# A change to a kernel

A Trainium2 kernel in Tile. Each change is traced through the code before it is run; then its result is given, and at the end why.

## The inputs

From the reference program:

~~~python
D_MODEL = 1024
BATCH = 1
SEQ = 512
DEPTH = 1
GRID_W = 64
N_HEADS = 8
HEAD_DIM = 64
ATTN_WIDTH = N_HEADS * HEAD_DIM
CONV_WIDTH = D_MODEL // 2
CONV_K = 3
WIN_ROWS_MAX = 8
WIN_COLS = 16
Q_COL_BLOCK = 16
KEY_COL_SPAN = 32
D_FF = 4 * D_MODEL
EPS = 1e-6
NEG_INF = -1e30
PROJ_SPLITS = [ATTN_WIDTH, ATTN_WIDTH, ATTN_WIDTH, CONV_WIDTH, CONV_WIDTH, CONV_WIDTH, D_MODEL]
PROJ_WIDTH = 3 * ATTN_WIDTH + 3 * CONV_WIDTH + 2 * D_MODEL
DEPTH_2 = 2
N_A_LAYERS = DEPTH_2 // 2
N_B_LAYERS = DEPTH_2 - N_A_LAYERS
D_FF_2 = 2816
RMS_EPS = 1e-6
RWKV_HEAD = 64
RWKV_HEADS = D_MODEL // RWKV_HEAD
DECAY_LORA = 64
AAA_LORA = 64
GATE_LORA = 128
GN_EPS = 64e-5
ATT_HEAD = 64
Q_HEADS = D_MODEL // ATT_HEAD
KV_HEADS = 4
GROUP = Q_HEADS // KV_HEADS
WINDOW = 128
BLOCK = 128
KV_WIDTH = KV_HEADS * ATT_HEAD
MASK_VALUE = -1e30
_drawn_inputs = setup_inputs
def setup_inputs(seed=0):
    out = dict(first_inputs(seed))
    for name, value in second_inputs(seed + 1).items():
        if name != "x":
            out[name + "_2"] = value
    return out
def setup_inputs(seed=0):
    import zlib
    import numpy as np
    out = dict(_drawn_inputs(seed))
    spreads = {}
    factors = {'q_norm_g': 8.0,
     'k_norm_g': 8.0,
     'rwkv_w1_2': 8.0,
     'rwkv_w2_2': 8.0,
     'rwkv_gn_b_2': 3.492,
     'attn_b_q_2': 8.0}
    for name, (base, spread) in spreads.items():
        noise = np.random.default_rng([zlib.crc32(name.encode()), seed]).standard_normal(out[name].shape)
        drawn = base * np.exp(spread * noise) if base else spread * noise
        out[name] = __import__('jax').numpy.asarray(drawn.astype(out[name].dtype))
    for name, factor in factors.items():
        out[name] = (out[name] * factor).astype(out[name].dtype)
    return out
~~~

## The kernel

This version passes the check below. Parts that the changes do not touch are left out, as marked.

~~~python
import bisect
import heapq
import math
from contextlib import ExitStack
import numpy as np
import concourse.bass as bass
import concourse.tile as tile
from concourse import mybir
from concourse._compat import with_exitstack
F32 = mybir.dt.float32
F32R = mybir.dt.float32r
I32 = mybir.dt.int32
# ... lines 13 to 16 left out
P = 128
T = 512
D = 1024
DC = D // P
NEG = -1e30
NA = 54
# ... lines 23 to 34 left out
C_ID, C_ONES, C_BONES, C_UBLK, C_MA, C_SWA, C_SEL = 0, 128, 256, 384, 512, 640, 896
# ... lines 36 to 41 left out
    def place(self, ready, dur):
        s, e = self.s, self.e
        i, t = bisect.bisect_right(e, ready), ready
        if i < len(s) and s[i] <= t:
            t, i = e[i], i + 1
        first, begin = i, t
        while i < len(s) and s[i] - t < dur:
            dur -= s[i] - t
            t, i = e[i], i + 1
        t += dur
        end = t
        if i > first or (first > 0 and e[first - 1] >= begin):
            if first > 0 and e[first - 1] >= begin:
                first -= 1
                begin = s[first]
            end = max(t, e[i - 1])
        s[first:i] = [begin]
        e[first:i] = [end]
        return t
class _Emit:
# ... lines 62 to 66 left out
        self.lanes = {k: _Lane() for k in ("act", "vt", "gp", "hw", "dma")}
        self.w, self.r, self.slot, self.ring, self.banks = {}, {}, {}, {}, []
# ... lines 69 to 77 left out
    def ready(self, aps):
        return max((self.w.get(k, 0.0) for ap in aps for k in self.keys(ap)), default=0.0)
# ... lines 80 to 94 left out
        self.slot[name] = t
        for k in self.keys(ap):
            self.w[k] = t
    def gate(self, outs, t):
        return max([t] + [self.seq.get(ap.tensor.tag, 0.0) for ap in outs if self.is_new(ap)])
    @staticmethod
    def is_dram(ap):
        return ap.space == bass.MemoryType.DRAM
    def is_new(self, ap):
        return not self.is_dram(ap) and ap.tensor.name not in self.begun
    def begin(self, outs, t):
        for ap in outs:
            if self.is_new(ap):
                self.begun.add(ap.tensor.name)
                self.seq[ap.tensor.tag] = max(self.seq.get(ap.tensor.tag, 0.0), t)
    def done(self, outs, aps, t, lat):
        for ap in aps:
            n = ap.tensor.name
# ... lines 113 to 119 stand in the diff
            n *= d
        if eng == "act":
            dur = 0.16 + n / 1400.0
        elif eng == "gp":
# ... lines 124 to 127 left out
        t = self.lanes[eng].place(self.gate(outs, self.ready(outs + ins)), dur)
        self.begin(outs, t - dur)
        self.done(outs, outs + ins, t, 0.1)
    def dma(self, out, in_):
# ... lines 132 to 138 stand in the diff
    def pe(self, out, ins, dur):
# ... lines 140 to 146 left out
    def spawn(self, gen, delay=0.0):
        handle = {"done": False}
        self.n += 1
        heapq.heappush(self.q, (self.now + delay, self.n, gen, handle))
        return handle
    def _one(self):
        due, _, gen, handle = heapq.heappop(self.q)
# ... lines 154 to 178 left out
        self.em, self.eng, self.name = em, eng, name
# ... lines 180 to 193 left out
def tile_net(ctx: ExitStack, tc: tile.TileContext, a: dict, out: bass.AP, dbg=None, stop=None):
# ... lines 195 to 197 left out
    apool = ctx.enter_context(tc.tile_pool(name="apool", bufs=NA))
    wpool = ctx.enter_context(tc.tile_pool(name="wpool", bufs=5))
# ... lines 200 to 202 left out
    dram = ctx.enter_context(tc.tile_pool(name="dram", bufs=1, space=bass.MemoryType.DRAM))
    uid = [0]
# ... lines 205 to 212 stand in the diff
        return hpool.tile([P, 256], F32, tag="h", name=nm("h"))
    def PS():
        t_ = psum.tile([P, T], F32, tag="m", name=nm("m"))
        em.new(t_, "m")
        return t_
# ... lines 218 to 220 left out
    em = _Emit()
    vt, gp, act = _Engine(em, nc.vector, "vt"), _Engine(em, nc.gpsimd, "gp"), _Engine(em, nc.scalar, "act")
    dma = _Engine(em, nc.sync, "sync").dma_start
    MUL, ADD, SUB, MAX = ALU.mult, ALU.add, ALU.subtract, ALU.max
    HALF = (slice(0, 256), slice(256, 512))
    FULL = slice(0, 512)
# ... lines 227 to 229 left out
    ident = cst[:, C_ID : C_ID + 128]
# ... lines 231 to 236 left out
    def V(name, i=0):
        c = _VEC[name] + i
        return vec[:, c : c + 1]
    def mm(out_, lhsT, rhs, start=True, stop=True):
        nc.tensor.matmul(out_, lhsT=lhsT, rhs=rhs, start=start, stop=stop)
        n = 1
        for d in rhs.shape[1:]:
            n *= d
        m = lhsT.shape[-1]
        em.pe(out_, [lhsT, rhs], 0.0025 + (n if rhs.dtype == F32R else max(n, m) * (3 if m == 64 else 4)) / 2400.0)
# ... lines 247 to 253 left out
    def tt(eng, out_, in0, in1, op):
        eng.tensor_tensor(out=out_, in0=in0, in1=in1, op=op)
    def copy(out_, in_, scale=None):
        if scale is None:
            act.activation(out=out_, in_=in_, func=AF.Copy)
        else:
            act.activation(out=out_, in_=in_, func=AF.Copy, scale=scale)
    def wload(src, n, rows=P, eng=None):
        raw = wpool.tile([P, 1024], F32, tag="wr", name=nm("wr"), bufs=3)
        hi = wpool.tile([P, 1024], F32R, tag="wh", name=nm("wh"))
        lo = wpool.tile([P, 1024], F32R, tag="wl", name=nm("wl"))
        for t_, tag in ((raw, "wr"), (hi, "wh"), (lo, "wl")):
            em.new(t_, tag)
        dma(out=raw[:rows, :n], in_=src)
        copy(hi[:rows, :n], raw[:rows, :n])
        tt(eng or vt, lo[:rows, :n], raw[:rows, :n], hi[:rows, :n].bitcast(F32), SUB)
        return hi, lo
    def split_into(pair, src, cols=FULL, scale=None, eng=None):
        hi, lo = pair[0][:, cols], pair[1][:, cols]
# ... lines 273 to 283 left out
    def gemm(ps, w, n, ks, xs, cols=FULL, first=None, last=None, eng=None):
        first, last = ks[0] if first is None else first, ks[1] - 1 if last is None else last
        hi, lo = wload(w[n, :, ks[0] * 128 : ks[1] * 128], (ks[1] - ks[0]) * 128, eng=eng)
# ... lines 287 to 293 left out
        for hf in range(2):
# ... lines 295 to 314 left out
        vt.tensor_scalar(out=y.bitcast(I32), in0=v.bitcast(I32), scalar1=1, scalar2=None, op0=ALU.logical_shift_right)
        vt.tensor_scalar(out=y.bitcast(I32), in0=y.bitcast(I32), scalar1=-1.0, scalar2=float(0x5F3759DF), op0=MUL, op1=ADD)
        for _ in range(3):
# ... lines 318 to 320 left out
    class Stat:
# ... lines 322 to 326 left out
        def add(self, src, cols=FULL, eng=None):
            hs = [hf for hf in range(2) if cols in (FULL, HALF[hf])]
            if self.first[hs[0]]:
                act.activation(out=self.acc[:, cols], in_=src, func=AF.Square)
                for hf in hs:
                    self.first[hf] = False
            else:
# ... lines 334 to 339 stand in the diff
            ps = PS()
            for j in (2 * hf, 2 * hf + 1):
                mm(ps[:, j : j + 1], self.acc[:, j * 128 : (j + 1) * 128], onecol)
            y, v, t_ = self.s[:, 0:4][:, b], self.s[:, 4:8][:, b], self.s[:, 8:12][:, b]
            if self.pre is None:
                vt.tensor_scalar(out=v, in0=ps[:, b], scalar1=1.0 / D, scalar2=self.eps, op0=MUL, op1=ADD)
            else:
                pre = self.pre[:, b]
                vt.scalar_tensor_tensor(out=v, in0=ps[:, b], scalar=1.0 / D, in1=pre, op0=MUL, op1=MUL)
                tt(vt, v, v, pre, MUL)
                vt.tensor_scalar(out=v, in0=v, scalar1=self.eps, scalar2=None, op0=ADD)
            rsqrt_(y, v, t_)
            if self.pre is not None or self.post is not None:
                vt.scalar_tensor_tensor(out=y, in0=y, scalar=1.0 if self.post is None else self.post,
                                        in1=ones[:, 0:2] if self.pre is None else self.pre[:, b], op0=MUL, op1=MUL)
            if bcast:
                d = H()
                tt(vt, d.rearrange("p (j t) -> p j t", j=2), ident.unsqueeze(1).broadcast_to([P, 2, 128]),
                   y.unsqueeze(2).broadcast_to([P, 2, 128]), MUL)
                yield (d,)
                ps = PS()
                mm(ps[:, 0:256], ones, d)
                if self.rb is None:
                    self.rb = A()
                copy(self.rb[:, HALF[hf]], ps[:, 0:256])
            self.ready[hf] = True
# ... lines 366 to 386 left out
        t_ = A()
        dma(out=t_, in_=a["x"][:, c * T : (c + 1) * T])
# ... lines 389 to 396 left out
        st.add(x[c], eng=vt if c % 2 else gp)
    for hf in range(2):
# ... lines 399 to 411 left out
        f, tmp, v = s2[:, 0:32], s2[:, 32:64], ss[:, 0:32]
        v3, f3 = (t_.rearrange("p (j h) -> p j h", j=4) for t_ in (v, f))
        tt(vt, v3, v3, y1s[:, 0:4].unsqueeze(2).broadcast_to([P, 4, 8]), MUL)
        vt.tensor_scalar(out=v, in0=v, scalar1=1.0 / 64, scalar2=1e-6, op0=MUL, op1=ADD)
        rsqrt_(f, v, tmp)
        vt.scalar_tensor_tensor(out=f3, in0=f3, scalar=0.125 if part == 0 else 1.0,
                                in1=y1.unsqueeze(2).broadcast_to([P, 4, 8]), op0=MUL, op1=MUL)
# ... lines 419 to 439 left out
    dma(out=row, in_=a["row"])
# ... lines 441 to 444 left out
        t_ = A()
# ... lines 446 to 449 left out
        t_ = A()
        dma(out=t_[0:64, :], in_=vN[g // 2][64:128, :])
        dma(out=t_[64:128, :], in_=vN[g // 2 + 1][0:64, :])
# ... lines 453 to 495 left out
    with tc.tile_pool(name="bpool", bufs=3) as bias_p:
# ... lines 497 to 532 left out
        hi, lo = wload(a["w_br"][n], 1024)
# ... lines 534 to 540 left out
        mg.append(split(sg[0], eng=gp))
    h = []
    for c in range(DC):
        t_ = A()
        dma(out=t_, in_=a["x"][:, c * T : (c + 1) * T])
# ... lines 546 to 552 left out
        def add(self, c, cols=FULL):
            if self.xs:
                split_into(self.xs[c], h[c][:, cols], cols, V(self.gname, self.gidx + c))
            self.st.add(h[c][:, cols], cols)
            for hf in range(2):
                if cols in (FULL, HALF[hf]):
                    self.n[hf] += 1
                    if self.n[hf] == DC:
                        em.spawn(self.st.task(hf))
# ... lines 562 to 565 left out
        ps = PS()
# ... lines 567 to 571 left out
    for hf in range(2):
        cols = HALF[hf]
        for n, ps, (hi, lo) in zip(range(DC - 3, DC), pss, ws):
# ... lines 575 to 631 left out
    def post_norm(hf, o, so, gidx, on_h):
# ... lines 633 to 640 stand in the diff
                yield 0.0
# ... lines 642 to 645 left out
    def ffn(layer, i, en, on_h, perm=False):
# ... lines 647 to 650 left out
        st, so = en.st, None
        for lo_, hi_ in ((0, 8), (8, 16), (16, 22)):
            hid, waits = {}, []
            def hidden(j, pg, pu):
                hid[j] = pair()
                def fn():
                    s_ = A()
# ... lines 658 to 668 left out
                else:
                    waits.append(when(st.all, fn))
# ... lines 671 to 676 left out
            for j in js:
                if j >= 3:
                    em.until(lambda: all(w_["done"] for w_ in waits))
# ... lines 680 to 725 left out
    ffn(0, 0, en, en_r.add, perm=True)
# ... lines 727 to 731 left out
        dma(out=dst, in_=t_)
# ... lines 733 to 738 left out
        t_ = A()
        dma(out=t_, in_=src)
        return t_
    def fetch_q(d, q, j):
        t_ = A()
        dma(out=t_.rearrange("p (q t) -> p q t", q=4),
                          in_=d[j // 2][4 * q : 4 * q + 4, :, (j % 2) * 128 : (j % 2 + 1) * 128].rearrange("q p t -> p q t"))
# ... lines 746 to 751 stand in the diff
        vt.tensor_scalar(out=um[:, 0:48], in0=vec[:, _VEC["mu"] : _VEC["mu"] + 48], scalar1=-1.0, scalar2=1.0, op0=MUL, op1=ADD)
# ... lines 753 to 762 stand in the diff
            return gp if turn[0] % 2 else vt
        def mix_chunk(i, c, hf):
            t_ = H()
# ... lines 766 to 779 left out
            split_into((hi, lo), t_, HW, eng=vt if c % 3 == 2 else gp)
            return hi, lo
        def norm_task(hf):
            cols = HALF[hf]
# ... lines 784 to 789 stand in the diff
                cc = (c % 2) * 256
                uh[hf, c] = t_[:, cc : cc + 256]
                vt.scalar_tensor_tensor(out=uh[hf, c], in0=h[c][:, cols], scalar=V("norm_g", 16 + c),
                                        in1=en_r.st.rb[:, cols], op0=MUL, op1=MUL)
                dma(out=hsp[c, :, cols], in_=h[c][:, cols])
# ... lines 795 to 809 stand in the diff
        em.spawn(mix_task())
# ... lines 811 to 813 left out
        def token_major(w, i, last):
            pss = [PS() for _ in range(4)]
            ws = [wload(w[:, k0 * 512 : (k0 + 2) * 512], 1024, eng=alt()) for k0 in range(0, DC, 2)]
            for hf in range(2):
                for k in range(DC):
# ... lines 819 to 821 left out
                    for jj in range(2):
                        tb = slice(jj * 128, (jj + 1) * 128)
                        ps = pss[2 * hf + jj]
                        em.need(ps, xh[:, tb], xl[:, tb], hi[:, sl], lo[:, sl])
# ... lines 826 to 831 stand in the diff
            for k in range(DC):
                xh, xl = take(hf, i, k)
                sl = slice(k * m, (k + 1) * m)
# ... lines 835 to 840 stand in the diff
            kraw, kk, ss = [], [], S()
            for j in range(4):
                t_ = A()
                copy(t_, pss[j])
# ... lines 845 to 847 left out
                kk.append(q)
            for j in range(4):
# ... lines 850 to 855 stand in the diff
            vt.tensor_scalar(out=v, in0=v, scalar1=1e-24, scalar2=None, op0=MAX)
            rsqrt_(f, v, tmp)
            for j in range(4):
                t3 = kk[j].rearrange("p (h d) -> p h d", h=8)
                tt(vt, t3, t3, f[:, 8 * j : 8 * j + 8].unsqueeze(2).broadcast_to([P, 8, 64]), MUL)
                for dst, src in ((kd_, kraw), (kkd, kk)):
# ... lines 862 to 865 left out
# ... lines 866 to 871 stand in the diff
            act.activation(out=mid[0:64, :], in_=ps[0:64, HW], func=AF.Tanh)
            vt.memset(mid[64:65, :], 1.0)
            for q in range(2):
                w2 = A()
                dma(out=w2[0:65, :], in_=a["w2"][:, q * 512 : (q + 1) * 512])
                for jj in range(2):
# ... lines 878 to 884 left out
                    for c in range(4):
                        mm(pl[:, c * 128 : (c + 1) * 128], sig[:, c * 128 : (c + 1) * 128], ublk)
# ... lines 887 to 892 stand in the diff
            for n in range(DC):
                p2 = PS()
                yield (p2, hi, lo, mh, ml)
                sl = slice(n * 128, (n + 1) * 128)
                mm3(p2[:, HW], hi[0:rows, sl], lo[0:rows, sl], mh[0:rows, :], ml[0:rows, :], True, True)
                done_(n, p2)
        def a_task(hf, ps):
            x_ = A(F32R)
            mh, ml = x_[:, 0:256], x_[:, 256:512]
            copy(mh[0:64, :], ps[0:64, HW])
            tt(vt, ml[0:64, :], ps[0:64, HW], mh[0:64, :].bitcast(F32), SUB)
            def fin(n, p2):
                t_ = H()
# ... lines 906 to 911 stand in the diff
# ... lines 912 to 915 left out
            def fin(n, p2):
                t_ = H()
# ... lines 918 to 923 stand in the diff
            for j in range(4):
                t_ = A()
                copy(t_, pss[j])
                spill(vd[j // 2][(j % 2) * 128 : (j % 2 + 1) * 128, wh * 512 : (wh + 1) * 512], t_)
                vn.append(t_)
            for j in range(4):
# ... lines 930 to 933 left out
# ... lines 934 to 943 stand in the diff
            yield (kk, aa)
            b_, k2 = A(), aa
            vt.scalar_tensor_tensor(out=b_, in0=kk, scalar=-1.0, in1=aa, op0=MUL, op1=MUL)
            for p in range(4):
                ps_ = slice(p * 128, (p + 1) * 128)
# ... lines 949 to 954 stand in the diff
# ... lines 955 to 957 left out
            vt.tensor_copy(pc[:, 0:8].rearrange("p (q c) -> p q c", q=4),
# ... lines 959 to 973 stand in the diff
                    gp.tensor_copy(e4[pr, :, 0:1], tv(kk, pr, c, 0, 1))
                    ob, ok = (0, 64) if e == 0 else (64, 0)
# ... lines 976 to 991 stand in the diff
                    pa = PS()
                    yield (pa, bk, ee)
                    for p in range(4):
                        mm(pa[:, p * 128 : (p + 1) * 128], bk[pr, p * 128 : (p + 1) * 128], ee[pr, p * 128 : (p + 1) * 128])
                    p4 = pa.rearrange("p (q f) -> p q f", q=4)
                    copy(f4[pr, c], p4[pr, :, 0:64])
                    tt(vt, rb4[pr, c], p4[pr, :, 64:128], mA[pr, 64:128].unsqueeze(1).broadcast_to([64, 4, 64]), MUL)
                    tt(vt, ee.rearrange("p (q f) -> p q f", q=4)[qr], p4[qr], mA[qr].unsqueeze(1).broadcast_to([64, 4, 128]), MUL)
                pn = PS()
                for p in range(4):
# ... lines 1002 to 1095 stand in the diff
        zq = {}
        def gn_task(q, j, py):
            while ("g", j // 2) not in flags:
                yield 0.3
            bon, gg = fetch(bond[q, j]), fetch_q(gd, q, j)
            yn = A()
            y4 = yn.rearrange("p (q e d) -> p q e d", q=4, e=2)
            for e in range(2):
                copy(y4[:, :, e, :], py[e][:, 0:256].rearrange("p (q d) -> p q d", q=4))
            y3 = yn.rearrange("p (h d) -> p h d", h=8)
            s = S()
            mean, v, f, tmp = (s[:, 8 * i : 8 * i + 8] for i in range(4))
            vt.tensor_reduce(out=mean, in_=y3, axis=AX.X, op=ADD)
            vt.tensor_scalar(out=mean, in0=mean, scalar1=1.0 / 64, scalar2=None, op0=MUL)
            tt(gp, y3, y3, mean.unsqueeze(2).broadcast_to([P, 8, 64]), SUB)
# ... lines 1111 to 1116 left out
            pt = PS()
            yield (pt, yn)
            for p in range(4):
                transpose(pt[:, p * 128 : (p + 1) * 128], yn[:, p * 128 : (p + 1) * 128])
            y_ = A()
            for p in range(4):
                ps_ = slice(p * 128, (p + 1) * 128)
# ... lines 1124 to 1129 stand in the diff
                if key not in zq:
                    zq[key] = pair()
                src = y_[:, pp * 256 : (pp + 1) * 256].rearrange("p (q t) -> p q t", q=2)
# ... lines 1133 to 1138 stand in the diff
            def SV():
                return ipool.tile([P, T], F32, tag="sv", name=nm("sv"), bufs=7)
# ... lines 1141 to 1143 left out
            for c in range(8):
                j, par = c // 2, c % 2
# ... lines 1146 to 1155 left out
                ee = [E.pop((q, e, c)) for e in range(2)]
# ... lines 1157 to 1166 left out
                for p in range(4):
                    for e in range(2):
                        hr = slice(64 * e, 64 * e + 64)
                        mm(pu[hr, p * 64 : p * 64 + 64], TT[q, j][hr, (par * 4 + p) * 64 : (par * 4 + p + 1) * 64],
                           rr[hr, p * 64 : p * 64 + 64])
                for e in range(2):
                    hr = slice(64 * e, 64 * e + 64)
                    vt.tensor_copy(uv4[hr, :, e, :], pu[hr, 0:256].rearrange("p (q d) -> p q d", q=4))
                if par == 0:
                    py = [PS(), PS()]
                yield (uv,)
                if c < 7:
                    psn = PS()
                    for p in range(4):
                        for e in range(2):
                            mm(psn[64 * e : 64 * e + 64, p * 64 : p * 64 + 64], bkn[:, p * 128 + 64 * e : p * 128 + 64 * e + 64],
# ... lines 1183 to 1190 left out
                    sn4 = sv_next.rearrange("p (q e d) -> p q e d", q=4, e=2)
# ... lines 1192 to 1197 stand in the diff
                    hr = slice(64 * e, 64 * e + 64)
                    for p in range(4):
# ... lines 1200 to 1206 stand in the diff
        em.spawn(prep_task())
        for wh in range(2):
# ... lines 1209 to 1218 stand in the diff
            for hf in range(2):
                for k in range(DC):
                    xh, xl = take(hf, R_, k)
                    sl = slice(k * 128, (k + 1) * 128)
                    em.need(ps, hi[:, sl], lo[:, sl], xh, xl)
# ... lines 1224 to 1229 stand in the diff
                spill(rd[hf][n], t_[:, HALF[hf]])
            if n % 4 == 3:
                flags["r", n // 4] = True
        for hf in range(2):
            mixed[hf, R_] = None
        for q in range(2):
            em.spawn(scan_task(q))
        for wh in range(2):
# ... lines 1238 to 1244 stand in the diff
            xz = {k: tuple(t_[:, (k % 2) * 256 : (k % 2 + 1) * 256] for t_ in zq[hf, k // 2]) for k in range(DC)}
            if hf == 1:
                h = [A() for _ in range(DC)]
# ... lines 1248 to 1258 stand in the diff
        def __init__(self, *args):
            self.args, self.e = args, None
        def add(self, c, cols=FULL):
            if self.e is None:
                self.e = Entry(*self.args)
            self.e.add(c, cols)
# ... lines 1265 to 1273 left out
    with tc.tile_pool(name="ipool", bufs=1) as ipool:
# ... lines 1275 to 1304 left out
        t_ = A()
# ... lines 1306 to 1313 left out
        t_ = kvpool.tile([P, 256], F32, name=nm("vsh"))
        vt.scalar_tensor_tensor(out=t_, in0=vss[j][:, 0:256], scalar=en_kv.st.y[:, j : j + 1],
                                in1=row[:, R_BV : R_BV + 256], op0=MUL, op1=ADD)
# ... lines 1317 to 1326 left out
    vt.tensor_scalar(out=bq[:, 0:8], in0=vec[:, _VEC["b_q"] : _VEC["b_q"] + 8], scalar1=0.125, scalar2=None, op0=MUL)
# ... lines 1328 to 1381 left out
        ps = PS()
# ... lines 1383 to 1387 left out
    so = Stat()
    en = Entry("norm_g", 48 + 32)
    for hf in range(2):
        if hf == 1:
            em.until(lambda: att1["done"])
        cols = HALF[hf]
# ... lines 1394 to 1400 left out
        dma(out=out[:, c * T : (c + 1) * T][:, cols], in_=h[c][:, cols])
# ... lines 1402 to 1408 left out
    same = (i[:, None] // 64) == (i[None, :] // 64)
# ... lines 1410 to 1496 left out
def kernel(**inputs):
# ... lines 1498 to 1503 left out
    for name, arr in packed.items():
        arrays[f"in_{name}_dram"] = arr
        aps[name] = nc.dram_tensor(f"in_{name}_dram", arr.shape, F32, kind="ExternalInput").ap()
# ... lines 1507 to 1512 left out
~~~

## The check

Each version is built for the chip and then run in the instruction-level simulator with its race detector on. The run must end, and the outputs must be finite and agree with the reference within bounds. A version can fail by a data race, a semaphore race, a deadlock, NaN or inf, wrong values, a read of memory that it has not written, or a refusal by the build. The simulator fills memory that was never written with NaN and refuses most reads of bytes that still belong to an earlier tile. Tile gives a tile its slot at its first write; tiles of one tag take their slots in the order in which the code first writes them, while other ready work may be reordered; a deadlock over slots is found when the kernel is built.

## Change 1, to the kernel above

~~~diff
--- before.py
+++ after.py
@@ -113,7 +113,7 @@
             self.r[n] = max(self.r.get(n, 0.0), t)
         for ap in outs:
             for k in self.keys(ap):
-                self.w[k] = t + lat
+                self.w[k] = max(self.w.get(k, 0.0), t + lat) if self.is_dram(ap) else t + lat
     def op(self, eng, name, outs, ins):
         n = 1
         for d in (ins[0] if name == "tensor_reduce" else outs[0]).shape[1:]:
@@ -132,7 +132,7 @@
         n = 4
         for d in out.shape:
             n *= d
-        t = self.lanes["hw"].place(self.gate([out], self.ready([out, in_])), 0.46)
+        t = self.lanes["hw"].place(self.gate([out], self.ready([in_] if self.is_dram(out) else [out, in_])), 0.46)
         self.begin([out], t - 0.46)
         t = self.lanes["dma"].place(t + 0.6, n / 340e3 + 0.05)
         self.done([out], [out, in_], t, 1.4)
@@ -205,8 +205,14 @@
     def nm(s):
         uid[0] += 1
         return f"{s}{uid[0]}"
+    live = [0]
     def A(dt=F32):
+        live[0] += 1
         return apool.tile([P, T], dt, tag="a", name=nm("a"))
+    def free(n):
+        live[0] -= n
+    def room(n):
+        return live[0] + n <= NA
     def S():
         return spool.tile([P, 64], F32, tag="s", name=nm("s"))
     def H():
@@ -334,6 +340,7 @@
                 q = A()
                 act.activation(out=q[:, cols], in_=src, func=AF.Square)
                 tt(eng or gp, self.acc[:, cols], self.acc[:, cols], q[:, cols], ADD)
+                free(1)
         def task(self, hf, bcast=True):
             b = slice(2 * hf, 2 * hf + 2)
             yield (self.acc[:, HALF[hf]],)
@@ -633,8 +640,9 @@
         yield from so.task(hf)
         cols = HALF[hf]
         for c in range(DC):
-            tt(gp if c % 4 == 3 else vt, o[c][:, cols], o[c][:, cols], so.rb[:, cols], MUL)
-            vt.scalar_tensor_tensor(out=h[c][:, cols], in0=o[c][:, cols], scalar=V("norm_g", gidx + c),
+            oc = o[c] if o[c].shape[1] == 256 else o[c][:, cols]
+            tt(gp if c % 4 == 3 else vt, oc, oc, so.rb[:, cols], MUL)
+            vt.scalar_tensor_tensor(out=h[c][:, cols], in0=oc, scalar=V("norm_g", gidx + c),
                                     in1=h[c][:, cols], op0=MUL, op1=ADD)
             on_h(c, cols)
             if c % 2:
@@ -746,6 +754,7 @@
         return t_
     def rwkv():
         nonlocal h
+        live[0] = 8 + 8 + 4
         uh = {}
         edge = S()
         um, oka = S(), S()
@@ -753,10 +762,11 @@
         vt.tensor_scalar(out=oka[:, 0:8], in0=vec[:, _VEC["k_a"] : _VEC["k_a"] + 8], scalar1=-1.0, scalar2=1.0, op0=MUL, op1=ADD)
         HW = slice(0, 256)
         R_, W_, K_, V_, A_, G_ = range(6)
-        ORDER = [(0, K_), (1, K_), (0, W_), (0, A_), (0, G_), (1, W_), (1, A_), (1, G_), (0, R_), (1, R_), (0, V_), (1, V_)]
+        ORDER = [(0, K_), (1, K_), (0, W_), (0, A_), (0, R_), (1, R_), (0, V_), (1, V_), (1, W_), (1, A_), (0, G_), (1, G_)]
         mixed = {x: [] for x in ORDER}
         made, used, flags = [0], [0], {}
         AHEAD = 28
+        MARGIN = [1]
         turn = [0]
         def alt():
             turn[0] += 1
@@ -784,6 +794,8 @@
             while not en_r.st.ready[hf]:
                 yield 0.25
             yield (en_r.st.rb[:, cols],)
+            if hf == 1:
+                free(8 + 2)
             for c in range(DC):
                 if c % 2 == 0:
                     t_ = A()
@@ -795,15 +807,18 @@
                 if hf == 0:
                     vt.tensor_copy(edge[:, c : c + 1], uh[0, c][:, 255:256])
                 yield (uh[hf, c],)
+            if hf == 1:
+                free(8 + 2)
         def mix_task():
             for hf, i in ORDER:
                 for c in range(DC):
-                    while made[0] >= used[0] + AHEAD or (hf, c) not in uh:
+                    while made[0] >= used[0] + AHEAD or (hf, c) not in uh or not room(MARGIN[0]):
                         yield 0.25
                     mixed[hf, i].append(mix_chunk(i, c, hf))
                     made[0] += 1
-                    if i == V_:
+                    if i == G_:
                         uh.pop((hf, c))
+                        free(c % 2)
                     yield mixed[hf, i][max(c - 2, 0)]
         for hf in range(2):
             em.spawn(norm_task(hf))
@@ -826,6 +841,7 @@
                         mm3(ps, xh[:, tb], xl[:, tb], hi[:, sl], lo[:, sl], k == 0, k == DC - 1)
                     if last:
                         used[0] += 1
+                        free(1)
             return pss
         def lora1(hi, lo, m, hf, i):
             ps = PS()
@@ -835,6 +851,7 @@
                 em.need(ps[:m, HW], hi[:, sl], lo[:, sl], xh, xl)
                 mm3(ps[:m, HW], hi[:, sl], lo[:, sl], xh, xl, k == 0, k == DC - 1)
                 used[0] += 1
+                free(1)
             mixed[hf, i] = None
             return ps
         def keys_task(wh, pss):
@@ -850,6 +867,7 @@
                 sq = A()
                 act.activation(out=sq, in_=kk[j], func=AF.Square)
                 vt.tensor_reduce(out=ss[:, 8 * j : 8 * j + 8], in_=sq.rearrange("p (h d) -> p h d", h=8), axis=AX.X, op=ADD)
+                free(1)
                 yield (ss,)
             s2 = S()
             f, tmp, v = s2[:, 0:32], s2[:, 32:64], ss[:, 0:32]
@@ -866,6 +884,7 @@
                     t_ = A()
                     copy(t_, ps)
                     spill(dst[wh, j], t_)
+                    free(2)
                 flags["k", j // 2, wh] = j % 2 == 1
         def decay_task(hf, ps):
             mid = H()
@@ -887,6 +906,8 @@
                     t_ = A()
                     copy(t_, pl)
                     spill(lgd[q, 2 * hf + jj], t_)
+                    free(2)
+                free(1)
             flags["lg", hf] = True
         def lora2(hf, w, rows, mh, ml, done_):
             hi, lo = wload(a[w], 1024, rows=rows)
@@ -906,6 +927,7 @@
                 act.activation(out=t_, in_=p2[:, HW], func=AF.Sigmoid, bias=V("a0", n))
                 spill(ad[hf][n], t_)
             yield from lora2(hf, "a2", 64, mh, ml, fin)
+            free(1)
             flags["a", hf] = True
         def g_task(hf, ps):
             mid = H()
@@ -918,6 +940,7 @@
                 copy(t_, p2[:, HW])
                 spill(gd[hf][n], t_)
             yield from lora2(hf, "g2", 128, mh, ml, fin)
+            free(1)
             flags["g", hf] = True
         def values_task(wh, pss):
             vn = []
@@ -934,10 +957,18 @@
                 t_ = A()
                 copy(t_, ps)
                 spill(vtd[wh, j], t_)
+                free(2)
                 flags["v", j // 2, wh] = j % 2 == 1
         E, ARB, BKN, TT, PC, F = {}, {}, {}, {}, {}, {}
         done = {"prep": -1, "scan": [-1, -1], "z": [-1, -1]}
-        fsc, xsc, tsc = ([dram.tile([4, 8, 2, 2, 1024], F32, name=f"{n_}{b}") for b in range(2)] for n_ in ("fsc", "xsc", "tsc"))
+        fsc = [dram.tile([2, 32, 1024], F32, name=f"fsc{j}") for j in range(4)]
+        xsc = [dram.tile([2, 8, 128, 64], F32, name=f"xsc{j}") for j in range(4)]
+        zero = A()
+        free(1)
+        gp.memset(zero, 0.0)
+        for j in range(4):
+            for q in range(2):
+                dma(out=xsc[j][q].rearrange("u (x y) i -> (u x) (y i)", x=16), in_=zero)
         def prep(q, j):
             kk, aa = fetch(kkd[q, j]), fetch_q(ad, q, j)
             k_, lg, r_ = fetch(kd_[q, j]), fetch(lgd[q, j]), fetch_q(rd, q, j)
@@ -949,6 +980,7 @@
                 act.activation(out=k2[:, ps_], in_=aa[:, ps_], func=AF.Identity, scale=V("k_a", 4 * q + p),
                                bias=oka[:, 4 * q + p : 4 * q + p + 1])
             tt(vt, k2, k2, k_, MUL)
+            free(1)
             yield (lg, r_)
             ip, pp_ = A(), lg
             act.activation(out=ip, in_=lg, func=AF.Exp, scale=-1.0)
@@ -959,15 +991,17 @@
                            pp_.rearrange("p (q c t) -> p q c t", q=4, c=2)[:, :, :, 63])
             def tv(t_, pr, c, x0=0, x1=64):
                 return t_.rearrange("p (q c t) -> p q c t", q=4, c=2)[pr, :, c, x0:x1]
-            bks = []
+            ff, rb_t = A(), A()
+            F[q, j], ARB[q, j] = ff, rb_t
+            f4 = ff.rearrange("p (c q f) -> p c q f", c=2, q=4)
+            rb4 = rb_t.rearrange("p (c q f) -> p c q f", c=2, q=4)
             for c in range(2):
-                bk = A()
-                bks.append(bk)
+                bk, cg = A(), 2 * j + c
                 b4 = bk.rearrange("p (q f) -> p q f", q=4)
                 for e in range(2):
                     pr = slice(64 * e, 64 * e + 64)
                     ee = A()
-                    E[q, e, 2 * j + c] = ee
+                    E[q, e, cg] = ee
                     e4 = ee.rearrange("p (q f) -> p q f", q=4)
                     tt(vt, e4[pr, :, 64:128], tv(r_, pr, c), tv(pp_, pr, c), MUL)
                     tt(gp, e4[pr, :, 1:64], tv(kk, pr, c, 1, 64), tv(pp_, pr, c, 0, 63), MUL)
@@ -976,16 +1010,6 @@
                     tt(gp if e else vt, b4[pr, :, ob : ob + 64], tv(b_, pr, c), tv(ip, pr, c), MUL)
                     tt(vt, b4[pr, :, ok : ok + 64], tv(k2, pr, c), tv(ip, pr, c), MUL)
                     yield (k2,)
-            rk = A()
-            for p in range(4):
-                ps_ = slice(p * 128, (p + 1) * 128)
-                vt.scalar_tensor_tensor(out=rk[:, ps_], in0=r_[:, ps_], scalar=V("r_k", 4 * q + p), in1=k2[:, ps_], op0=MUL, op1=MUL)
-            ff, rb_t = A(), A()
-            F[q, j], ARB[q, j] = ff, rb_t
-            f4 = ff.rearrange("p (c q f) -> p c q f", c=2, q=4)
-            rb4 = rb_t.rearrange("p (c q f) -> p c q f", c=2, q=4)
-            for c in range(2):
-                bk, cg = bks[c], 2 * j + c
                 for e in range(2):
                     pr, qr = slice(64 * e, 64 * e + 64), slice(64 - 64 * e, 128 - 64 * e)
                     ee = E[q, e, cg]
@@ -1002,94 +1026,98 @@
                     transpose(pn[:, p * 128 : (p + 1) * 128], bk[:, p * 128 : (p + 1) * 128])
                 BKN[q, cg] = A()
                 copy(BKN[q, cg], pn)
+                free(1)
+            free(4)
             f8 = ff.rearrange("p (u f) -> p u f", u=8)
             for e in range(2):
                 for b in range(2):
                     r0 = 64 * e + 32 * b
-                    dma(out=fsc[j // 2][2 * (j % 2) + q, :, e, b, :].rearrange("u (s t) -> s u t", s=32),
+                    dma(out=fsc[j].rearrange("b (q u e) (s t) -> b q e s u t", q=2, e=2, s=32)[b, q, e],
                         in_=f8[r0 : r0 + 32, :, 32 * b : 32 * b + 32])
+            rk = A()
+            for p in range(4):
+                ps_ = slice(p * 128, (p + 1) * 128)
+                vt.scalar_tensor_tensor(out=rk[:, ps_], in0=r_[:, ps_], scalar=V("r_k", 4 * q + p), in1=k2[:, ps_], op0=MUL, op1=MUL)
+            free(2)
             prepped[0] += 1
-            if prepped[0] % 4 == 0:
-                em.spawn(inverse(j // 2))
+            if prepped[0] % 2 == 0:
+                em.spawn(inverse(j))
+            em.spawn(bonus(q, j, rk))
+        def bonus(q, j, rk):
             while not flags.get(("v", j // 2, q)):
                 yield 0.3
             vT = fetch(vtd[q, j])
+            yield (vT, rk)
             pbn = PS()
             yield (pbn, rk)
             mm(pbn, bones, rk)
             tt(vt, vT, pbn, vT, MUL)
             spill(bond[q, j], vT)
-        def inverse(jp):
-            at, X = (ipool.tile([P, 1024], F32, tag=s_, name=f"{s_}{jp}") for s_ in ("iat", "ix"))
-            dma(out=at, in_=fsc[jp].rearrange("a b e d f -> (a b e d) f"))
+            free(2)
+        def inverse(j):
+            at = ipool.tile([P, 1024], F32, tag="iat", name=nm("iat"))
+            X = A()
+            for w in range(2):
+                dma(out=at[64 * w : 64 * w + 64, :], in_=fsc[j].rearrange("b u f -> (b u) f"))
             gp.memset(X, 0.0)
-            gp.memset(X[:, 0:1024:33], 1.0)
-            X4, A4 = (t_.rearrange("u (k i) -> u k i", k=32) for t_ in (X, at))
+            for w in range(2):
+                gp.memset(X[64 * w : 64 * w + 64, w:T:34], 1.0)
+            yield (at, X)
+            X4, A4 = X.rearrange("u (k i) -> u k i", i=32), at.rearrange("u (k i) -> u k i", k=32)
             for i in range(31):
-                m = 31 - i
-                sh = [P, i + 1, m]
+                m, r = 31 - i, i // 2 + 1
+                sh = [P, r, m]
                 tmp = H()
-                o = tmp[:, 0 : (i + 1) * m].rearrange("u (k i) -> u k i", i=m)
-                xo = X4[:, 0 : i + 1, i + 1 : 32]
-                tt(vt, o, X4[:, 0 : i + 1, i : i + 1].broadcast_to(sh), A4[:, i : i + 1, i + 1 : 32].broadcast_to(sh), MUL)
+                o = tmp[:, 0 : r * m].rearrange("u (k i) -> u k i", i=m)
+                xo = X4[:, 0:r, i + 1 : 32]
+                tt(vt, o, X4[:, 0:r, i : i + 1].broadcast_to(sh), A4[:, i : i + 1, i + 1 : 32].broadcast_to(sh), MUL)
                 tt(vt, xo, xo, o, ADD)
-                if i % 4 == 3:
-                    yield (X[:, 0:1],)
-            dma(out=xsc[jp].rearrange("a b e d f -> (a b e d) f"), in_=X)
-            for s_ in range(2):
-                tr = A()
-                vt.tensor_copy(tr.rearrange("u (i k) -> u i k", i=16), X4[:, :, 16 * s_ : 16 * s_ + 16].rearrange("u k i -> u i k"))
-                dma(out=tsc[jp].rearrange("a b e d f -> (a b e d) f")[:, s_ * 512 : (s_ + 1) * 512], in_=tr)
+            xd = xsc[j].rearrange("q u (e b k w) (c i) -> b w c (q u e) k i", e=2, b=2, w=2, c=2)
+            for w in range(2):
+                for b in range(2):
+                    p0 = 64 * w + 32 * b
+                    dma(out=xd[b, w, b], in_=X4[p0 : p0 + 32])
+            free(1)
             tiles = []
             for q in range(2):
-                for j in (2 * jp, 2 * jp + 1):
-                    t_, t11 = A(), H()
-                    t8, t4 = t_.rearrange("p (u f) -> p u f", u=8), t_.rearrange("p (c q f) -> p c q f", c=2, q=4)
-                    gp.memset(t_, 0.0)
-                    a_ = 2 * (j % 2) + q
-                    for e in range(2):
-                        for b in range(2):
-                            r0 = 64 * e + 32 * b
-                            dma(out=t8[r0 : r0 + 32, :, 32 * b : 32 * b + 32],
-                                in_=xsc[jp][a_, :, e, b, :].rearrange("u (k i) -> k u i", k=32))
-                        dma(out=t11[64 * e : 64 * e + 32, :].rearrange("p (u f) -> p u f", u=8),
-                            in_=tsc[jp][a_, :, e, 0, :].rearrange("u (k i) -> k u i", k=32))
-                    tiles.append((j, q, t_, t4, t11))
-                    yield (t_, t11)
-            for j, q, t_, t4, t11 in tiles:
+                t_ = A()
+                dma(out=t_.rearrange("p (u i) -> p u i", u=8), in_=xsc[j][q].rearrange("u p i -> p u i"))
+                tiles.append(t_)
+            RA, RB = ([slice(64 * e + o_, 64 * e + o_ + 32) for e in range(2)] for o_ in (0, 32))
+            UE = [(u, e, slice(u * 32, u * 32 + 32)) for u in range(8) for e in range(2)]
+            for q in range(2):
+                t_, f = tiles[q], F.pop((q, j))
+                t8 = t_.rearrange("p (u i) -> p u i", u=8)
+                pt = PS()
+                yield (pt, t_)
+                for u, e, cs in UE:
+                    mm(pt[RA[e], cs], t8[RA[e], u, 0:32], ident[RA[e], RA[e]])
+                t11 = H()
+                for e in range(2):
+                    copy(t11[RA[e], :], pt[RA[e], 0:256])
                 pg = PS()
-                yield (pg, F[q, j], t11)
-                for c in range(2):
-                    for p in range(4):
-                        for e in range(2):
-                            ra, rb_ = slice(64 * e, 64 * e + 32), slice(64 * e + 32, 64 * e + 64)
-                            cs = slice((c * 4 + p) * 32, (c * 4 + p + 1) * 32)
-                            mm(pg[rb_, cs], F[q, j][ra, (c * 4 + p) * 64 + 32 : (c * 4 + p) * 64 + 64], t11[ra, cs])
+                yield (pg, t11)
+                for u, e, cs in UE:
+                    mm(pg[RB[e], cs], f[RA[e], u * 64 + 32 : u * 64 + 64], t11[RA[e], cs])
                 g_ = H()
                 for e in range(2):
-                    rb_ = slice(64 * e + 32, 64 * e + 64)
-                    copy(g_[rb_, :], pg[rb_, 0:256])
-                F.pop((q, j))
+                    copy(g_[RB[e], :], pg[RB[e], 0:256])
                 pw = PS()
-                yield (pw, g_, t_)
-                for c in range(2):
-                    for p in range(4):
-                        for e in range(2):
-                            ra, rb_ = slice(64 * e, 64 * e + 32), slice(64 * e + 32, 64 * e + 64)
-                            cs = slice((c * 4 + p) * 32, (c * 4 + p + 1) * 32)
-                            mm(pw[ra, cs], g_[rb_, cs], t4[rb_, c, p, 32:64])
+                yield (pw, g_)
+                for u, e, cs in UE:
+                    mm(pw[RA[e], cs], g_[RB[e], cs], t8[RB[e], u, 32:64])
                 for e in range(2):
-                    ra = slice(64 * e, 64 * e + 32)
-                    copy(t4[ra, :, :, 32:64], pw[ra, 0:256].rearrange("p (c q f) -> p c q f", c=2, q=4))
+                    copy(t8[RA[e], :, 32:64], pw[RA[e], 0:256].rearrange("p (u i) -> p u i", u=8))
                 TT[q, j] = t_
-            done["inv"] = jp
+                free(1)
         prepped, scanned = [0], [0]
         def prep_task():
             for n in range(8):
-                hf, q, j = n // 4, (n // 2) % 2, 2 * (n // 4) + n % 2
+                j, q = n // 2, n % 2
+                hf = j // 2
                 while not all(flags.get(n_) for n_ in (("k", hf, q), ("lg", hf), ("a", hf), ("r", q))):
                     yield 0.3
-                while n >= prepped[0] + 2 or n >= scanned[0] + (5 if used[0] == 96 else 4) or (n == 3 and used[0] < 84):
+                while n >= prepped[0] + 2 or not room(14):
                     yield 0.3
                 em.spawn(prep(q, j))
                 yield 0.3
@@ -1124,6 +1152,7 @@
                 act.activation(out=y_[:, ps_], in_=pt[:, ps_], func=AF.Identity, scale=V("gn_g", 4 * q + p), bias=V("gn_b", 4 * q + p))
             tt(vt, y_, y_, bon, ADD)
             tt(vt, y_, y_, gg, MUL)
+            free(4)
             hf, jj = j // 2, j % 2
             for pp in range(2):
                 key = (hf, 2 * q + pp)
@@ -1133,6 +1162,7 @@
                 hi, lo = (t_.rearrange("p (q t) -> p q t", q=2)[:, :, jj * 128 : (jj + 1) * 128] for t_ in zq[key])
                 copy(hi, src)
                 tt(vt, lo, src, hi.bitcast(F32), SUB)
+            free(1)
             done["z"][q] = j
         def scan_task(q):
             snat = py = None
@@ -1192,6 +1222,7 @@
                     for e in range(2):
                         hr = slice(64 * e, 64 * e + 64)
                         tt(vt, sn4[hr, :, e, :], st3[hr], pc3[hr].broadcast_to([64, 4, 64]), MUL)
+                    free(1)
                     snat = H()
                     tt(gp, snat.rearrange("p (q d) -> p q d", q=4), st3, pc3.broadcast_to([P, 4, 64]), MUL)
                 for e in range(2):
@@ -1200,7 +1231,9 @@
                         yo = py[e][par * 64 : par * 64 + 64, p * 64 : p * 64 + 64]
                         mm(yo, ee[e][:, p * 128 + 64 : p * 128 + 128], sv4[:, p, e, :], True, False)
                         mm(yo, ARB[q, j][hr, (par * 4 + p) * 64 : (par * 4 + p + 1) * 64], uv4[hr, p, e, :], False, True)
+                free(2 if c < 7 else 3)
                 if par == 1:
+                    free(2)
                     em.spawn(gn_task(q, j, py))
                     TT.pop((q, j)), ARB.pop((q, j)), PC.pop((q, j))
                     scanned[0] += 1
@@ -1209,10 +1242,15 @@
             em.spawn(keys_task(wh, token_major(a["w_k"][wh], K_, wh == 1)))
         for hf in range(2):
             mixed[hf, K_] = None
-        lw = [wload(a[n_], 8 * m, eng=vt) for n_, m in (("w1", 64), ("a1", 64), ("g1", 128))]
-        for hf in range(2):
-            for (hi, lo), m, i, task in zip(lw, (64, 64, 128), (W_, A_, G_), (decay_task, a_task, g_task)):
-                em.spawn(task(hf, lora1(hi, lo, m, hf, i)))
+        LORA = {W_: ("w1", 64, decay_task), A_: ("a1", 64, a_task), G_: ("g1", 128, g_task)}
+        def loras(items):
+            lw = {}
+            for hf, i in items:
+                n_, m, task = LORA[i]
+                if i not in lw:
+                    lw[i] = wload(a[n_], 8 * m, eng=vt)
+                em.spawn(task(hf, lora1(*lw[i], m, hf, i)))
+        loras([(0, W_), (0, A_)])
         for n in range(DC):
             ps = PS()
             hi, lo = wload(a["w_r"][n], 1024, eng=alt())
@@ -1224,6 +1262,7 @@
                     mm3(ps[:, HALF[hf]], hi[:, sl], lo[:, sl], xh, xl, k == 0, k == DC - 1)
                     if n == DC - 1:
                         used[0] += 1
+                        free(1)
             t_ = A()
             copy(t_, ps)
             for hf in range(2):
@@ -1238,7 +1277,7 @@
             em.spawn(values_task(wh, token_major(a["w_v"][wh], V_, wh == 1)))
         for hf in range(2):
             mixed[hf, V_] = None
-        o = [A() for _ in range(DC)]
+        loras([(1, W_), (1, A_), (0, G_), (1, G_)])
         so = Stat()
         for hf in range(2):
             em.until(lambda: min(done["z"]) >= 2 * hf + 1)
@@ -1248,11 +1287,16 @@
                 for n in range(DC):
                     dma(out=h[n], in_=hsp[n])
                 em.spawn(post_norm(0, o, so, 24, en_f1.add))
+            o = []
             for n in range(DC):
                 ps = PS()
                 gemm(ps[:, HALF[hf]], a["rwkv_w_o"], n, (0, 8), xz, slice(0, 256))
-                copy(o[n][:, HALF[hf]], ps[:, HALF[hf]])
-                so.add(o[n][:, HALF[hf]], HALF[hf], eng=vt)
+                if n % 2 == 0:
+                    t_ = A()
+                o.append(t_[:, (n % 2) * 256 : (n % 2 + 1) * 256])
+                copy(o[n], ps[:, HALF[hf]])
+                so.add(o[n], HALF[hf], eng=vt)
+            free(8)
         em.spawn(post_norm(1, o, so, 24, en_f1.add))
     en_f1 = None
     class _Lazy:
~~~

### Trace

1. Hunks in order.
- `_Emit.done`/`dma`: changes the modelled time of DRAM writes. This is a Python estimate and adds no instruction.
- `live`, `free`, `room`: a count of tag "a" tiles against `NA = 54`, with `free` calls in many tasks.
- `post_norm` and the tail: `o` becomes 256-wide halves of four A tiles per half.
- `ORDER`: R and V come before (1,W), (1,A), (0,G), (1,G); `uh` is popped at `G_`.
- `fsc`/`xsc`: one DRAM tile per j, with `xsc` zeroed by DMA; `tsc` goes.
- `prep`: loops over c merged, `rk` moved, and a `bonus` task split off.
- `inverse(j)`: `X` becomes an A tile of 16 rows per partition, and the transpose moves to the PE.
- `prep_task`: order j, q and a `room(14)` gate. LORA calls are split in two.

2. Does `fsc` carry the right block? `"b (q u e) (s t)"` has 2·8·2 = 32 rows. Index `[b, q, e]` leaves [s=32, u=8, t=32], which equals `f8[r0:r0+32, :, 32*b:32*b+32]`. `at` loads (b u) = 64 rows twice, at partitions 0 and 64, so all 128 partitions are written before the loop reads them.

3. Is the split recurrence right? Partition half w holds row k = 2·kk + w. The ones go at `w:T:34`: 34·kk + w = kk·32 + (2kk+w), with kk 0..15 and a last index of 511. That is the identity.
- i = 0: r = 1, rows 0 (w=0) and 1 (w=1). X[1,0] is 0, so row 1 adds zero.
- i = 15: r = 8, rows up to 15.
- i = 30: r = 16, m = 1.
- Scratch r·m peaks at 8·17 = 136 (i = 14), below H's 256.

Rows beyond i add zero times a finite number. The result is the old one.

4. Where does X land? `"q u (e b k w) (c i) -> b w c (q u e) k i"`: 128 = 2·2·16·2 and 64 = 2·32. Strides are q 65536, u 8192, e 4096, so (q u e) merges into one step of 4096, count 32. `xd[b, w, b]` is [32,16,32], the same as `X4[p0:p0+32]`. Row e·64 + b·32 + 2k + w, column b·32 + i is the diagonal block. Off-diagonal bytes come from the zeroing DMA: (u x) = 128 rows by (y i) = 512 columns, matching `zero`. Zeroing, X write and `t_` read all go through one DRAM tile, so Tile orders them. No unwritten byte is read.

5. Does the PE transpose match the old `t11`? The Trainium skill's TensorE page gives `lhsT.T @ rhs`; with `ident[RA[e], RA[e]]` a true 32×32 identity block, `pt[RA[e], cs]` is the block transposed. Old `t11[i, u, k]` was X[k, i], the same thing. `t11` and `g_` are read only on the RA and RB rows that were copied. Each `mm` is a single start/stop group on its own columns, so a cleared bit harms no sum.

6. Do row tiles collide in a bank? For e = 0 and 1 the outputs of `pt` lie at partitions 0–31 and 64–95. The PSUM page gives the error for two row tiles of one tiling mode in one bank × quadrant, and within one quadrant of `pt` all writes come from one row tile. `pg` and `pw` also keep one row tile per quadrant. Closed.

7. Operand rules: the DVE inputs in the inverse loop start at partition 0. GpSimd memsets touch SBUF only. All PSUM evacuations are by ScalarE or VectorE.

8. Could `inverse(j)` start before both its preps? `prepped` is even when n and its predecessor finish. n = 2 may start once `prepped` is 1, while n = 1 is in flight, but n = 1 started earlier and does equal work, so it should finish first. `F.pop((q, j))` would raise otherwise. Unlikely to bite.

9. Does the mix order match the consumers? K, then (0,W),(0,A), R, V, then `loras([(1, W_), (1, A_), (0, G_), (1, G_)])`: identical to `ORDER`. `uh[0, c]` is popped at (0,G), the last use of half 0. Closed.

10. Do the counts balance? Prep takes kk, aa, k_, lg, r_, b_, ip and frees 1+4+2 = 7, and each bk in turn. E, BKN, TT and ARB go in the scan, rk and vT in `bonus`. In the R loop `t_ = A()` runs eight times and no `free` follows the spill, so the count drifts 8 too high. That is conservative.

11. Can the gate then hang emission? V frees only with `wh == 1`, so 16 chunks must be live together. With drift 8, `uh` 8, V 16 and two preps keeping 9 each (4 E, 2 BKN, TT, ARB, rk), the count is 50, within 54. A third prep would need live ≤ 40, meaning V at 6 or fewer. During R, `AHEAD = 28` already lets 12 V chunks be made, so this is not expected. After V, `loras` frees each chunk as used, and n = 2, 3 fit: 24 then 32, both under 40.

12. Can real slots overcommit? A prep peaks near 15 against `room(14)`, and two may overlap, so the count can pass 54 briefly. The drift of 8 gives slack, and excess first writes wait on tiles whose readers do not visibly depend on them. Mix chunk internals are left out.

13. Does the later g flag strand PSUM? `gn_task` waits for `("g", j // 2)` while holding `py`, two banks per (q, j). For j = 0 that is four banks. Reaching j = 1 needs n = 3 plus an inverse of 31 dependent steps, and n = 3 cannot fit before V is freed. (0,G) needs only about a dozen more chunks by then, so eight held banks look unlikely. The bank count itself is left out.

14. Tail: `em.spawn(post_norm(0, o, ...))` binds the first half's list before `o = []`. `o[c].shape[1] == 256` picks the bare slice. `so.add` gets 256 columns for 256. Removing the `ix` tile lowers `ipool` by 4 KiB per partition. In the second `loras` call three weight pairs plus `a2`/`g2` loads stay within five buffers by lifetime.

15. Weighing: layouts, values and ordering agree. The riskiest new access is the strided `xd[b, w, b]` write into the zeroed `xsc`; the zeroing loop and the dependency on one DRAM tile close it. What remains is a slot or bank deadlock from the rough `room` gate, which the printed counts do not produce. The forecast is a pass, with deadlock the likeliest failure.

Verdict before the run: it passes the check (chance of passing: 73 in 100).

### Result

The version passed the check.

## Why change 1 passed

A near version deadlocked:

~~~text
DeadlockException: Deadlock detected!
Tile a1854_10440 (needed by I-10454, InstTensorTensor from kernel.py::191) is waiting for a slot of tag 'a' of pool 'apool' (bufs=54); all of that tag's slots are held by a1466_8497, a1471_8531, a1472_8538, a1481_8583, a1499_8710, a1502_8722, a1503_8727, a1510_8756, a1661_9404, a1674_9470, a1678_9484, a1685_9509, a1692_9539, a1694_9549, a1708_9615, a1710_9625, a1712_9641, a1727_9721, a1729_9728, a1731_9735, a1767_10016, a1768_10017, a1770_10019, a1771_10025, a1780_10096, a1782_10099, a1783_10105, a1792_10182, a1793_10188, a1795_10200, a1797_10210, a1799_10220, a1801_10239, a1803_10246, a1805_1 [cut]
[cut]
~~~

From that version to this one (the hunks that bear on the fault; 27 others are left out):

~~~diff
--- before.py
+++ after.py
@@ -206,6 +206,12 @@
         uid[0] += 1
         return f"{s}{uid[0]}"
+    live = [0]
     def A(dt=F32):
+        live[0] += 1
         return apool.tile([P, T], dt, tag="a", name=nm("a"))
+    def free(n):
+        live[0] -= n
+    def room(n):
+        return live[0] + n <= NA
     def S():
         return spool.tile([P, 64], F32, tag="s", name=nm("s"))
@@ -758,4 +767,5 @@
         made, used, flags = [0], [0], {}
         AHEAD = 28
+        MARGIN = [1]
         turn = [0]
         def alt():
@@ -796,8 +808,10 @@
                     vt.tensor_copy(edge[:, c : c + 1], uh[0, c][:, 255:256])
                 yield (uh[hf, c],)
+            if hf == 1:
+                free(8 + 2)
         def mix_task():
             for hf, i in ORDER:
                 for c in range(DC):
-                    while made[0] >= used[0] + AHEAD or (hf, c) not in uh:
+                    while made[0] >= used[0] + AHEAD or (hf, c) not in uh or not room(MARGIN[0]):
                         yield 0.25
                     mixed[hf, i].append(mix_chunk(i, c, hf))
@@ -1086,5 +1118,5 @@
                 while not all(flags.get(n_) for n_ in (("k", hf, q), ("lg", hf), ("a", hf), ("r", q))):
                     yield 0.3
-                while n >= prepped[0] + 2 or n >= scanned[0] + 4:
+                while n >= prepped[0] + 2 or not room(14):
                     yield 0.3
                 em.spawn(prep(q, j))
@@ -1241,5 +1279,4 @@
             mixed[hf, V_] = None
         loras([(1, W_), (1, A_), (0, G_), (1, G_)])
-        o = [A() for _ in range(DC)]
         so = Stat()
         for hf in range(2):
@@ -1251,9 +1288,14 @@
                     dma(out=h[n], in_=hsp[n])
                 em.spawn(post_norm(0, o, so, 24, en_f1.add))
+            o = []
             for n in range(DC):
                 ps = PS()
                 gemm(ps[:, HALF[hf]], a["rwkv_w_o"], n, (0, 8), xz, slice(0, 256))
-                copy(o[n][:, HALF[hf]], ps[:, HALF[hf]])
-                so.add(o[n][:, HALF[hf]], HALF[hf], eng=vt)
+                if n % 2 == 0:
+                    t_ = A()
+                o.append(t_[:, (n % 2) * 256 : (n % 2 + 1) * 256])
+                copy(o[n], ps[:, HALF[hf]])
+                so.add(o[n], HALF[hf], eng=vt)
+            free(8)
         em.spawn(post_norm(1, o, so, 24, en_f1.add))
     en_f1 = None
~~~

The tightest place is tag `"a"`: `apool` has 54 slots, and Tile binds a slot at a tile's first write, in code order. If a tile early in that order waits on a slot, no other slot can come free, and the slot's last reader depends on that tile or on work behind it, the build finds a cycle.

In the near version the two producers did not know of each other. The only bound on the tiles that finished preps keep was `n >= scanned[0] + 4`, and the only bound on chunks mixed ahead was `made[0] >= used[0] + AHEAD`; the other conditions, `n >= prepped[0] + 2` and `(hf, c) not in uh`, count no tiles. A finished `prep` keeps 9 tiles (4 `E`, 2 `BKN`, `F`, `ARB`, `rk`), so these gates allow about 4·9 + 28 + 8 `uh` = 72 tiles. The message shows a tile needed by a TensorTensor waiting while all 54 slots of tag `'a'` are held. Which task wrote it is not named; likely a prep.

Change 1 ties both to one count: `not room(MARGIN[0])` stops a chunk at 54, and `not room(14)` stops a prep above 40. `o` also takes four tiles per half instead of eight at once. The rule, slots by first write and a build-time refusal, comes from the task's statement of the check and the message.

On a chip. No chip run of this version is shown, and a pass in the simulator leaves that open.

The trace in hindsight. The forecast was right. Steps 10 to 12 decided it: they count tiles against `room`, and step 12's peak of 15 recounts correctly.

Step 11, "24 then 32, both under 40", is false as a count: it omits chunks mixed ahead, which `AHEAD` lets reach 28 and `MARGIN` lets fill to 54. The prep gate waits until `lora1` frees them.

Step 15 names the `xd[b, w, b]` write only as the riskiest access. It ranks deadlock as the likeliest failure, and the near version's message bears that ranking out.

Steps 8, 12 and 13 rested on a guess about timing or on left-out lines (`mix_chunk`, the bank count). The pass settles them for this build's emission order only. Step 8 is also too sure that `F.pop((q, j))` would raise: `F[q, j]` is set before the `fsc` writes, and an `inverse(j)` that started too early would first load rows of `fsc[j]` that its prep had not yet written.

To carry over. When tasks emitted in an interleaved order share one slot tag, add up the tiles that all their gates allow together and compare with `bufs`; check that each gate reads one common count and that every release is counted.
